# A change to a kernel

A Trainium2 kernel in raw Bass. Each change is traced through the code before it is run; then its result is given, and at the end why.

## The inputs

From the reference program:

~~~python
D_MODEL = 1024
BATCH = 1
SEQ = 1024
DEPTH = 1
DEC_BATCH = 8
DEC_SEQ = 1
PAST_LEN = 1024
PAGE_SIZE = 128
HEAD_DIM = 64
MIX_W = D_MODEL
RET_W = MIX_W // 2
ATT_W = MIX_W - RET_W
H_RET = RET_W // HEAD_DIM
H_ATT = ATT_W // HEAD_DIM
PROJ_SPLITS = [RET_W, 2 * RET_W, 3 * RET_W, 4 * RET_W, 4 * RET_W + ATT_W, 4 * RET_W + 2 * ATT_W]
N_PROJ = 4 * RET_W + 3 * ATT_W
RET_CHUNK = 128
DIL_BRANCHES = ((128, 1), (512, 4), (2048, 16))
MAX_WINDOW = 2048
N_KEYS = 128
N_EXPERTS = N_KEYS * N_KEYS
PEER_HEADS = 8
PEER_QDIM = 128
PEER_HALF = PEER_QDIM // 2
PEER_TOPK = 16
PEER_BLOCK = 128
EPS = 1e-6
F32 = jnp.float32
kernel_name = "hymba_retention_dilated_peer_step"
_drawn_inputs = setup_inputs
def setup_inputs(seed: int = 0) -> dict:
    key = jax.random.key(seed)
    ks = jax.random.split(key, 20)
    win = min(MAX_WINDOW, PAST_LEN)
    def nrm(k, shape, s):
        return jax.random.normal(k, shape, F32) * s
    return {
        "x_prompt": nrm(ks[0], (BATCH, SEQ, D_MODEL), 1.0),
        "x_sample": nrm(ks[1], (DEC_BATCH, DEC_SEQ, D_MODEL), 1.0),
        "c_prompt": nrm(ks[2], (BATCH, D_MODEL), 1.0),
        "c_sample": nrm(ks[3], (DEC_BATCH, D_MODEL), 1.0),
        "state_ret": nrm(ks[4], (DEPTH, DEC_BATCH, H_RET, HEAD_DIM, HEAD_DIM), 0.5),
        "cache_win_k": nrm(ks[5], (DEPTH, DEC_BATCH, win, H_ATT, HEAD_DIM), 1.0),
        "cache_win_v": nrm(ks[6], (DEPTH, DEC_BATCH, win, H_ATT, HEAD_DIM), 1.0),
        "w_ada": nrm(ks[7], (DEPTH, D_MODEL, 6 * D_MODEL), 0.5 * D_MODEL ** -0.5),
        "b_ada": nrm(ks[8], (DEPTH, 6 * D_MODEL), 0.02),
        "g_norm1": 1.0 + nrm(ks[9], (DEPTH, D_MODEL), 0.02),
        "w_in": nrm(ks[10], (DEPTH, D_MODEL, N_PROJ), D_MODEL ** -0.5),
        "g_qn": 1.0 + nrm(ks[11], (DEPTH, H_ATT, HEAD_DIM), 0.02),
        "g_kn": 1.0 + nrm(ks[12], (DEPTH, H_ATT, HEAD_DIM), 0.02),
        "g_ret": 1.0 + nrm(ks[13], (DEPTH, H_RET, HEAD_DIM), 0.02),
        "w_out": nrm(ks[14], (DEPTH, MIX_W, D_MODEL), MIX_W ** -0.5),
        "g_norm2": 1.0 + nrm(ks[15], (DEPTH, D_MODEL), 0.02),
        "w_pq": nrm(ks[16], (DEPTH, D_MODEL, PEER_HEADS * PEER_QDIM), D_MODEL ** -0.5),
        "sub_keys": nrm(ks[17], (DEPTH, PEER_HEADS, 2, N_KEYS, PEER_HALF), PEER_HALF ** -0.5),
        "peer_u": nrm(ks[18], (DEPTH, N_EXPERTS, D_MODEL), D_MODEL ** -0.5),
        "peer_v": nrm(ks[19], (DEPTH, N_EXPERTS, D_MODEL), PEER_HEADS ** -0.5),
    }
def setup_inputs(seed=0):
    import zlib
    import numpy as np
    out = dict(_drawn_inputs(seed))
    spreads = {}
    factors = {'g_norm1': 2.92, 'g_qn': 24.403, 'g_kn': 8.238, 'g_ret': 8.0, 'g_norm2': 22.192}
    for name, (base, spread) in spreads.items():
        noise = np.random.default_rng([zlib.crc32(name.encode()), seed]).standard_normal(out[name].shape)
        drawn = base * np.exp(spread * noise) if base else spread * noise
        out[name] = __import__('jax').numpy.asarray(drawn.astype(out[name].dtype))
    for name, factor in factors.items():
        out[name] = (out[name] * factor).astype(out[name].dtype)
    return out
~~~

## The kernel

This version passes the check below. Parts that the changes do not touch are left out, as marked.

~~~python
from contextlib import ExitStack
import numpy as np
import concourse.bass as bass
from concourse import mybir
F32 = mybir.dt.float32
U32 = mybir.dt.uint32
ALU = mybir.AluOpType
ACT = mybir.ActivationFunctionType
AX = mybir.AxisListType.X
ds = bass.ds
P = 128
D = 1024
KT = D // P
T = 1024 // P
# ... lines 15 to 17 left out
HD = 64
HW = H * HD
# ... lines 20 to 31 left out
HP = 8
TOPK = 16
NK = 128
SLOTS = HP * TOPK
# ... lines 36 to 41 left out
ADA_CHUNKS = 6 * D // ADA_COLS
def halves(keys):
    return [slice(0, 512), slice(512, keys)] if keys > 512 else [slice(0, keys)]
def build(nc, a):
    with ExitStack() as whole:
        def sem(name):
            return whole.enter_context(nc.semaphore(name))
        psA = whole.enter_context(nc.psum_tensor("pairA", [P, 1024], F32))
        psS = whole.enter_context(nc.psum_tensor("pairS", [P, 1024], F32))
        psT = whole.enter_context(nc.psum_tensor("pairT", [P, 1024], F32))
        psO = [whole.enter_context(nc.psum_tensor(f"bank{6 + i}", [P, 512], F32)) for i in range(2)]
        def keep(name, shape, dt=F32):
# ... lines 54 to 60 stand in the diff
        s_w = [sem(f"weights{i}") for i in range(NB)]
        s_x = sem("x_loaded")
        early = (w, s_w, x, s_x)
        with ExitStack() as before:
            wd = [before.enter_context(nc.sbuf_tensor(f"sb_wd{i}", [P, KT, 512], F32)) for i in range(WBUF)]
            xs = before.enter_context(nc.sbuf_tensor("sb_xs", [B, D], F32))
# ... lines 67 to 69 left out
            condition(nc, a, sem, psT, psO, ident, tabs, subk, sample)
            decode(nc, a, sem, psA, psS, psT, psO, ident, tabs, subk, sc_s, sample, early)
        layer(nc, a, sem, psA, psS, psT, psO, ident, tabs, subk, sc_s, early)
def condition(nc, a, sem, psT, psO, ident, tabs, subk, sample):
    ps = [psT[:, 0:512], psT[:, 512:1024]]
    with ExitStack() as ctx:
        def sb(name, shape, dt=F32):
            return ctx.enter_context(nc.sbuf_tensor("ad_" + name, shape, dt))
# ... lines 78 to 85 left out
        s_const = sem("ada_const_loaded")
# ... lines 87 to 98 left out
        def _(sp):
            sp.dma_start(cT[:], a["cT"]).then_inc(s_c, 16)
            sp.dma_start(ident[:], a["c_ident"]).then_inc(s_ident, 16)
            for c in range(ADA_CHUNKS):
                if c >= WBUF:
                    sp.wait_ge(s_adamm, c - WBUF + 1)
                sp.dma_start(w[c % WBUF][:], w_ada[:, :, c * 512:(c + 1) * 512]).then_inc(s_ada[c % WBUF], 16)
# ... lines 106 to 117 stand in the diff
            act.activation(cT[:], cT[:], ACT.Silu).then_inc(s_silu, 1)
            for c in range(ADA_CHUNKS):
                act.wait_ge(s_adamm, c + 1)
                if c >= 2:
                    act.wait_ge(s_adaT, c - 1)
                act.activation(arow[c % 2][0:NC9, :], ps[c % 2][0:NC9, :], ACT.Copy).then_inc(s_arow, 1)
        @block.tensor
        def _(pe):
            def turn_ada(c):
                pe.wait_ge(s_arow, c + 1)
                for m in range(4):
                    col = (c * 4 + m) * NC9
                    last = pe.transpose(psO[1][:, col:col + NC9], arow[c % 2][0:NC9, m * P:(m + 1) * P],
# ... lines 131 to 146 left out
        def _(dve):
            steps = [0]
            def step(ins):
                steps[0] += 1
# ... lines 151 to 157 stand in the diff
            for n, (sc, sh, gt) in enumerate(((1, 0, 2), (4, 3, 5))):
                gb = gnT[:, n, :].unsqueeze(2).to_broadcast([P, KT, NC9])
                step(dve.scalar_tensor_tensor(out=tabs[:, 3 * n, :, :], in0=sec[sc], scalar=1.0, in1=gb,
# ... lines 161 to 164 left out
def decode(nc, a, sem, psA, psT2, psT, psO, ident, tabs, subk, sc_s, sample, early):
    psS = [psA, psT2]
    ps = [psT[:, 0:512], psT[:, 512:1024]]
    BH = B * H
    ROWS_S = HP * B
# ... lines 170 to 172 left out
    with ExitStack() as ctx:
        def sb(name, shape, dt=F32):
            return ctx.enter_context(nc.sbuf_tensor("de_" + name, shape, dt))
        w, s_w, xs, s_xs = sample
        xns = sb("xns", [B, D])
        h2s = sb("h2s", [B, D])
        junk = h2s
        rows = sb("rows", [NC9, 3, D])
        gts = sb("gts", [B, D])
        h2sT = sb("h2sT", [P, KT, B])
        q_s = xns
        qT_s = sb("qT_s", [P, HP * (ROWS_S + B)])
        hTs = sb("hTs", [P, KT, B])
        mixs = sb("mixs", [B, D])
# ... lines 187 to 245 left out
        s_st = sem("sample_stored")
        s_ch = sem("sample_dve_step")
        s_sp = sem("sample_turns")
        s_sa = sem("sample_turns_copied")
# ... lines 250 to 257 left out
        def _(sp):
            def cache(n):
                if n >= KVBUF:
                    sp.wait_ge(s_kvu, n - KVBUF + 1)
                src = a["k_sel" if n < LOTS else "v_sel"][:, n % LOTS, :]
                sp.dma_start(kv[n % KVBUF][:], src).then_inc(s_kv[n % KVBUF], 16)
            for c in range(WBUF, LOADS):
                if c == WBUF:
                    for tile, name in smalls:
                        sp.dma_start(tile[:], a[name]).then_inc(s_ld, 16)
# ... lines 268 to 270 left out
                if c >= WBUF and c - WBUF < NPROJ:
                    sp.wait_ge(s_proj, c - WBUF + 1)
                elif c >= WBUF + NPROJ:
                    sp.wait_ge(s_wo, c - WBUF - NPROJ + 1)
# ... lines 275 to 280 left out
                sp.dma_start(w[c % WBUF][:], src).then_inc(s_w[c % WBUF], 16)
            w_next, s_w_next, x_next, s_x_next = early
            sp.dma_start(x_next[:], a["x_all"][0:P, :]).then_inc(s_x_next, 16)
            for i in range(NB):
                ks, at = slice(i * CK % KT, i * CK % KT + CK), ORDER[i * CK // KT] * HW
                sp.dma_start(w_next[i][:], w_in[:, ks, at:at + HW]).then_inc(s_w_next[i], 16)
        @block.gpsimd
        def _(pool):
            pool.memset(qT_s[:], 0.0).then_inc(s_z, 1)
# ... lines 290 to 296 left out
            pool.dma_start(a["wv_sample"], pj[:, 6, :]).then_inc(s_st, 16)
            pool.wait_ge(s_akn, 1)
            pool.dma_start(a["wk_sample"], pj[:, 5, :]).then_inc(s_st, 16)
            pool.wait_ge(s_state, 1)
            pool.dma_start(a["ret_sample"], s0[:].rearrange("p d e -> p (d e)")).then_inc(s_st, 16)
# ... lines 302 to 306 left out
            pool.dma_start(a["gt2_sample"], gts[:]).then_inc(s_st, 16)
            pool.dma_start(a["h2"][0:3, :].rearrange("(o r) n -> o r n", o=1), rows[B:NC9, :, :]).then_inc(s_st, 16)
            pool.wait_ge(s_h2, 2)
            pool.dma_start(a["x_mid"][T * P:T * P + B, :], xms[:]).then_inc(s_st, 16)
            pool.dma_start(a["h2"][T * P:T * P + B, :], h2s[:]).then_inc(s_st, 16)
            pool.wait_ge(s_st, 16 * STORES)
        @block.scalar
        def _(act):
            act.wait_ge(s_var, 1)
            act.activation(stB[:, 2:3], stB[:, 1:2], ACT.Sqrt).then_inc(s_std, 1)
            for c in range(NPROJ):
                act.wait_ge(s_proj, c + 1)
                act.activation(proj[:, c, :], ps[c % 2][0:B, :], ACT.Copy).then_inc(s_pc, 1)
            for n in range(4):
                act.wait_ge(s_rows, n + 1)
                if n < 3:
                    act.activation(rows[:, n, :], psS[n % 2][0:NC9, :], ACT.Copy).then_inc(s_rowc, 1)
                else:
                    act.activation(gts[:], psS[n % 2][0:B, :], ACT.Copy).then_inc(s_rowc, 1)
# ... lines 326 to 329 left out
            for e in range(2):
                rows_e = slice(e * HD, e * HD + HD)
                act.activation(qpad[rows_e, :].rearrange("p (i c) -> p i c", c=BH + 2)[:, :, e:e + 1],
                               psO[0][rows_e, 0:BH].rearrange("p (i e) -> p i e", e=2)[:, :, e:e + 1], ACT.Copy)\
# ... lines 334 to 339 left out
            act.activation(ppad[:].rearrange("p j (b c) -> p j b c", b=B)[:, :, :, 0:H],
                           psO[0][:, 0:2 * BH].rearrange("p (j b h) -> p j b h", j=2, b=B), ACT.Copy).then_inc(s_pp, 1)
# ... lines 342 to 346 left out
            act.activation(h2sT[:], psO[1][:, 0:KT * B].rearrange("p (k b) -> p k b", b=B), ACT.Copy).then_inc(s_sa, 1)
            act.wait_ge(s_sp, 2)
            act.activation(q_s[:], psS[1][0:B, :], ACT.Copy).then_inc(s_sa, 1)
            act.wait_ge(s_sp, 3)
# ... lines 351 to 357 stand in the diff
            pe.wait_ge(s_xn, 1)
            for k in range(KT):
                last = pe.transpose(psO[0][:, k * B:(k + 1) * B], xns[:, k * P:(k + 1) * P], ident[0:B, 0:B])
# ... lines 361 to 370 left out
            for n, sec_no in enumerate((2, 3, 4, 5)):
                if n >= 2:
                    pe.wait_ge(s_rowc, n - 1)
                for k in range(KT):
                    last = pe.transpose(psS[n % 2][0:NC9, k * P:(k + 1) * P], tabs[:, sec_no, k, :], ident[:])
                last.then_inc(s_rows, 1)
            pe.wait_ge(s_aq, 1)
            pe.transpose(psO[0][:, 0:BH], aq2[:].rearrange("p e d -> p (e d)"), ident[0:BH, 0:BH]).then_inc(s_aT, 1)
            pe.wait_ge(s_qp, 2)
            for n in range(LOTS):
                pe.wait_ge(s_kv[n % KVBUF], 16 * (n // KVBUF + 1))
                for j in range(2 * G):
                    i = n * 2 * G + j
                    last = pe.matmul(psO[1][0:BH, 0:NSEL], qpad[:, i * BH:(i + 1) * BH],
# ... lines 385 to 388 left out
            for j in range(2):
                last = pe.transpose(psO[0][:, j * BH:(j + 1) * BH], S[:, j * P:(j + 1) * P], ident[0:BH, 0:BH])
            last.then_inc(s_PT, 1)
            pe.wait_ge(s_pp, 1)
            for n in range(LOTS, 2 * LOTS):
                pe.wait_ge(s_kv[n % KVBUF], 16 * (n // KVBUF + 1))
                for m in range(4):
                    b, j = (n - LOTS) * 2 + m // 2, m % 2
                    last = pe.matmul(psO[1][0:BH, :], ppad[:, j, b * BH:(b + 1) * BH],
# ... lines 398 to 401 left out
            for k in range(KT):
                last = pe.transpose(psO[1][:, k * B:(k + 1) * B], mixs[:, k * P:(k + 1) * P], ident[0:B, 0:B])
# ... lines 404 to 406 left out
            for c in range(NPROJ, CHUNKS):
                pe.wait_ge(s_w[c % WBUF], 16 * (c // WBUF + 1))
                n = c - NPROJ
                for k in range(KT):
                    last = pe.matmul(psS[0][0:B, n * 512:(n + 1) * 512], mixTs[:, k, :], w[c % WBUF][:, k, :],
# ... lines 412 to 414 left out
            for k in range(KT):
                last = pe.transpose(psO[1][:, k * B:(k + 1) * B], h2s[:, k * P:(k + 1) * P], ident[0:B, 0:B])
            last.then_inc(s_sp, 1)
            pe.wait_ge(s_sa, 1)
            for half in range(2):
                c = CHUNKS + half
                pe.wait_ge(s_w[c % WBUF], 16 * (c // WBUF + 1))
                for k in range(KT):
                    last = pe.matmul(psS[1][0:B, half * 512:half * 512 + 512], h2sT[:, k, :], w[c % WBUF][:, k, :],
                                     start=(k == 0), stop=(k == KT - 1))
            last.then_inc(s_sp, 1)
            pe.wait_ge(s_sa, 2)
            for h in range(HP):
# ... lines 428 to 436 stand in the diff
            steps = [0]
            def step(ins):
                steps[0] += 1
                ins.then_inc(s_ch, 1)
                dve.wait_ge(s_ch, steps[0])
            def norm(src, n):
                step(dve.tensor_tensor_reduce(junk[:], src[:], src[:], 1.0, 0.0, ALU.mult, ALU.add, stB[:, 0:1]))
                dve.tensor_scalar(stB[:, 1:2], stB[:, 0:1], 1.0 / D, EPS, ALU.mult, ALU.add).then_inc(s_var, 1)
# ... lines 445 to 450 left out
            step(dve.tensor_tensor(hTs[:], psO[0][:, 0:KT * B].rearrange("p (k b) -> p k b", b=B),
# ... lines 452 to 455 left out
            qk = pj[:, 4:6, :]
            step(dve.tensor_tensor(sq[:], qk, qk, ALU.mult))
# ... lines 458 to 461 left out
            step(dve.tensor_tensor(qk, qk, st[:, 6:8].unsqueeze(2).to_broadcast([BH, 2, HD]), ALU.mult))
            dve.tensor_tensor(qk, qk, gqk[:], ALU.mult).then_inc(s_akn, 1)
# ... lines 464 to 510 left out
            dve.tensor_copy(mixTs[:], psO[1][:, 0:KT * B].rearrange("p (k b) -> p k b", b=B)).then_inc(s_mTc, 1)
# ... lines 512 to 519 left out
def layer(nc, a, sem, psA, psS, psT, psO, ident, tabs, subk, sc_s, early):
# ... lines 521 to 524 left out
    ROWS_S = HP * B
# ... lines 526 to 562 left out
    with ExitStack() as ctx:
        def sb(name, shape, dt=F32):
            return ctx.enter_context(nc.sbuf_tensor("pr_" + name, shape, dt))
# ... lines 566 to 570 left out
        h2b = kTva[:, 0:B * D].rearrange("p (b d) -> p b d", b=B)
# ... lines 572 to 582 left out
        qk = sb("qk", [P, 2 * HW])
        rows4 = sb("rows4", [P, 4, HW])
        gt1row = rows4[:, 0:2, :].rearrange("p a c -> p (a c)")
# ... lines 586 to 590 left out
        sp = [sb(f"sp{i}", [P, 1024]) for i in range(2)]
        pt = sb("pt", [P, 1024])
        st = sb("st", [P, 64])
        ss, var, std, rstd = (st[:, i:i + 1] for i in range(4))
# ... lines 595 to 597 left out
        mu = st[:, 32:40]
        st16 = sb("st16", [P, 4, 16])
        ssq, varq, stdq, rstdq = (st16[:, i, :] for i in range(4))
# ... lines 601 to 607 stand in the diff
        cand = sb("cand", [P, TOPK, TOPK])
        hit = cand
        top = sb("top", [P, 3, TOPK])
# ... lines 611 to 622 left out
        expert_s = sb("expert_s", [ROWS_S, TOPK])
        delta_s = sb("delta_s", [ROWS_S, TOPK])
        gate_s = sb("gate_s", [ROWS_S, TOPK])
        gsum_s = sb("gsum_s", [ROWS_S, 2])
# ... lines 627 to 630 left out
        gt2s, xmid_s, y_s = x[0:B, :], sp[0][0:B, :], sp[1][0:B, :]
        yT = qk[:].rearrange("p (k i) -> p k i", k=KT)
        staged = sp[1][:].rearrange("p (u c) -> p u c", u=2)
        hTB = sp[0][:].rearrange("p (k i) -> p k i", k=KT)
        def x_of(t):
            return pt if t in SECOND else x
        def hT_of(t):
            return hTB if t in SECOND else hT[:]
        def qk_of(t):
            return raw[:, 0:2, :].rearrange("p a c -> p (a c)") if t in SECOND else qk[:]
        def rows_of(t):
            return raw[:, 2:6, :] if t in SECOND else rows4[:]
        s_const = sem("layer_const_loaded")
# ... lines 644 to 657 left out
        s_T = sem("turned_in_psum")
# ... lines 659 to 673 left out
        s_mix = sem("mixed")
        s_xm = sem("x_mid_chunk")
        s_h2 = sem("h2_ready")
# ... lines 677 to 686 stand in the diff
        s_g = [sem(f"gathered{i}") for i in range(RING)]
        s_ge = sem("gates_exp")
# ... lines 689 to 693 left out
        s_free = sem("ring_free")
        s_y = sem("peer_summed")
# ... lines 696 to 702 stand in the diff
        s_gts = sem("sample_gates")
        s_xs = sem("sample_experts_stored")
# ... lines 705 to 719 left out
        def parts_of(t):
            return [slice(0, min(512, keys_of(t)))] + ([slice(512, keys_of(t))] if t >= 4 else [])
        block = ctx.enter_context(nc.Block())
        @block.sync
        def _(spq):
            def chunk(t, c):
# ... lines 726 to 728 left out
                n, ks = c // 4, slice(c % 4 * CK, c % 4 * CK + CK)
# ... lines 730 to 737 left out
            def load_x(t):
                if t in SECOND:
                    spq.wait_ge(s_h2, t - 1)
                elif t >= 1:
                    spq.wait_ge(s_T, 14 * (t - 1) + 12)
                spq.dma_start(x_of(t)[:], a["x_all"][t * P:(t + 1) * P, :]).then_inc(s_x, 16)
            def load_rows(t):
                if own(t):
                    spq.wait_ge(s_gated, t + 1)
                    spq.dma_start(gt1row, a["h2"][0:1, :].to_broadcast([P, D])).then_inc(s_rows, 16)
                    spq.dma_start(b2row, a["h2"][2:3, :].to_broadcast([P, D])).then_inc(s_rows, 16)
                spq.wait_ge(s_pv, t * H + H)
                spq.dma_start(sp[0][:], a["x_all"][t * P:(t + 1) * P, :]).then_inc(s_rows, 16)
                spq.dma_start(pt[:], a["h2"][1:2, :].to_broadcast([P, D])).then_inc(s_rows, 16)
            def store_keys(t):
                spq.wait_ge(s_qkn, t + 1)
                spq.dma_start(a["wk_prompt"][t * P:(t + 1) * P, :], qk_of(t)[:, HW:2 * HW]).then_inc(s_owk, 16)
# ... lines 755 to 771 stand in the diff
                    if c < n:
                        chunk(t, c)
                    elif t + 1 < T:
                        chunk(t + 1, c - n)
            for tile, src in consts:
                spq.dma_start(tile[:], src).then_inc(s_const, 16)
            spq.dma_start(gqT[:], a["g_qk"][0:1, 0:HW].rearrange("o (g p) -> p (o g)", p=P),
                          allow_slow_non_contiguous=True).then_inc(s_const, 16)
            spq.wait_ge(s_init, 3)
            spq.dma_start(gretT[0:HD, :], a["g_ret_rows"][0:1, :].rearrange("o (h d) -> d (o h)", d=HD),
                          allow_slow_non_contiguous=True).then_inc(s_const, 16)
            for t in range(T):
# ... lines 784 to 790 left out
                        store_values(t + 1)
                else:
# ... lines 793 to 805 stand in the diff
            spq.wait_ge(s_state, T)
            ret = a["ret_prompt"].rearrange("(g e d) f -> e d g f", e=2, d=HD)
# ... lines 808 to 814 stand in the diff
            spq.dma_start(gt2s, a["gt2_sample"]).then_inc(s_ws, 16)
            spq.dma_start(xmid_s, a["x_mid"][T * P:T * P + B, :]).then_inc(s_ws, 16)
            for b in range(B):
                row = a["h2"][T * P + b:T * P + b + 1, :].to_broadcast([P, D])
# ... lines 819 to 823 left out
            for dst, name in ((expT_f, "expert_s"), (gateT, "gate_s")):
                for h in range(HP):
# ... lines 826 to 828 left out
            spq.wait_ge(s_out, T + 1)
            spq.dma_start(a["y_sample"], y_s).then_inc(s_ys, 16)
            spq.wait_ge(s_owk, 16 * T)
            spq.wait_ge(s_oret, 32)
            spq.wait_ge(s_ys, 16)
            spq.wait_ge(s_st, 16 * T)
        @block.gpsimd
        def _(pool):
# ... lines 837 to 849 left out
            pool.wait_ge(s_xl, 32 * HP)
# ... lines 851 to 857 left out
        def _(act):
            def front():
                for t in range(T):
# ... lines 861 to 873 left out
                    def queries(t):
                        act.wait_ge(s_T, 14 * t + 14)
                        act.activation(qT[:].rearrange("p h i -> p (h i)"), psT[:], ACT.Copy).then_inc(s_TA, 1)
                    def second(i):
                        if t in FIRST:
                            p = FIRST[t]
                            act.wait_ge(s_pjB, NPROJ * p + i + 1)
                            if i == 1:
                                act.wait_ge(s_owk, 16 * t)
                            if i < 6:
                                act.activation(raw[:, i, :], psO[1][:], ACT.Silu if i == 5 else ACT.Copy).then_inc(s_evB, 1)
                            else:
                                act.activation(staged[:, 1, :], psO[1][:], ACT.Copy).then_inc(s_av, 1)
                                act.activation(va[:, t + 1, :].rearrange("p (h e) -> p h e", e=VA)[:, :, 0:HD],
                                               psO[1][:].rearrange("p (h d) -> p h d", d=HD), ACT.Copy).then_inc(s_evB, 1)
                    def turned_aqk():
                        if t == 0:
                            act.wait_ge(s_const, 16 * (len(consts) + 2))
                            act.wait_ge(s_init, 3)
                        act.wait_ge(s_T, 14 * t + 1)
                        for g in range(G):
                            act.activation(aqT[:, g, :], psT[:, g * P:(g + 1) * P], ACT.Identity, scale=gqT[:, g:g + 1])
                        act.activation(kT[:, :, t * P:(t + 1) * P],
                                       psT[:, 512:1024].rearrange("p (g i) -> p g i", g=G), ACT.Copy).then_inc(s_TA, 1)
                    def turned_rqk():
                        act.wait_ge(s_T, 14 * t + 2)
                        act.activation(turned[:, 0:2].rearrange("p a g i -> p (a g i)"), psT[:], ACT.Copy).then_inc(s_TA, 1)
# ... lines 901 to 903 left out
                    if own(t):
# ... lines 905 to 924 left out
                        act.activation(rows4[:, 2, :], psS[:, 0:512], ACT.Copy).then_inc(s_evA, 1)
# ... lines 926 to 931 left out
                        act.activation(rows4[:, 3, :], psS[:, 512:1024], ACT.Silu).then_inc(s_evA, 1)
# ... lines 933 to 935 left out
                        act.activation(staged[:, 0, :], psS[:, 0:512], ACT.Copy).then_inc(s_av, 1)
                        act.activation(va[:, t, :].rearrange("p (h e) -> p h e", e=VA)[:, :, 0:HD],
                                       psS[:, 0:512].rearrange("p (h d) -> p h d", d=HD), ACT.Copy).then_inc(s_evA, 1)
# ... lines 939 to 955 left out
                    act.wait_ge(s_T, 14 * t + 12)
# ... lines 957 to 964 left out
                    act.wait_ge(s_T, 14 * t + 13)
                    act.activation(hT[:].rearrange("p k i -> p (k i)"), psT[:], ACT.Copy).then_inc(s_TA, 1)
                    for j in range(2):
                        yield mark(t, 39 + j // 2)
                        act.wait_ge(s_pj, PROJ0[t + 1])
                        act.activation(sp[1][:, j * 512:(j + 1) * 512], psS[:, j * 512:(j + 1) * 512],
                                       ACT.Copy).then_inc(s_q, 1)
# ... lines 972 to 974 left out
            def scores_out(n):
                act.wait_ge(s_sc, n + 1)
                if n >= 1:
                    act.wait_ge(s_scu, n)
                act.activation(sc[:], psO[0][:, 0:2 * NK], ACT.Copy).then_inc(s_scc, 1)
# ... lines 980 to 1018 left out
        def _(pe):
# ... lines 1020 to 1047 left out
            def front():
                for t in range(T):
                    rows = rows_of(t)
                    rv, kw = rows[:, 2, :], rows[:, 1, :]
                    def turn_queries(t):
                        pe.wait_ge(s_q, 2 * t + 2)
                        turn(sp[1], 0, KT).then_inc(s_T, 1)
                    def turn_qk():
                        pe.wait_ge(s_qkn, t + 1)
                        turn(qk_of(t), 0, KT).then_inc(s_T, 1)
                    def turn_rqk():
# ... lines 1059 to 1063 left out
                        turn(rows[:, 0:2, :].rearrange("p a c -> p (a c)"), 0, KT).then_inc(s_T, 1)
# ... lines 1065 to 1143 left out
                    last.then_inc(s_T, 1)
# ... lines 1145 to 1151 left out
                    def turn_probs(h):
# ... lines 1153 to 1157 left out
                        turn(sp[h % 2], 0, t + 1).then_inc(s_T, 1)
                    def weighted(h):
                        pe.wait_ge(s_PT, t * H + h + 1)
                        out = psO[1][:, h * VA:(h + 1) * VA] if h < H - 1 else psT[:, 0:VA]
                        for k in range(t + 1):
                            last = pe.matmul(out, pt[:, k * P:(k + 1) * P],
# ... lines 1164 to 1177 left out
                    turn(x, 0, KT).then_inc(s_T, 1)
# ... lines 1179 to 1186 left out
                    turn(h2[t % 2], 0, KT).then_inc(s_T, 1)
                    for k in range(KT):
                        yield mark(t, 34 + k // 2)
                        if k == 0:
                            pe.wait_ge(s_TA, 5 * t + 4)
                            pe.wait_ge(s_xm, 2 * t + 2)
                        across(t, 1, k, hT)
                    if t not in SECOND or t == T - 1:
                        yield mark_queries(t)
                        turn_queries(t)
            def peer_scores(n):
# ... lines 1198 to 1204 stand in the diff
            for n in range(AHEAD):
                peer_scores(n)
            for n in range(N):
                t, h = n // HP, n % HP
                for q in range(GROUPS):
                    if q == 0 and h == 0 and t >= 1:
                        pe.wait_ge(s_yT, t)
                        for k in range(KT):
                            last = pe.transpose(psA[:, k * P:(k + 1) * P], yT[:, k, :], ident[:])
                        last.then_inc(s_yb, 1)
                        pe.wait_ge(s_out, t)
                    pe.wait_ge(s_dg, n * GROUPS + q + 1)
                    for s in range(q * GRP, q * GRP + GRP):
                        for k in range(KT):
                            last = pe.matmul(psA[:, k * P:(k + 1) * P],
                                             ring[s % RING][:, D + k * P:D + (k + 1) * P], ident[:],
# ... lines 1221 to 1227 left out
            for k in range(KT):
                last = pe.transpose(psA[:, k * P:(k + 1) * P], yT[:, k, :], ident[:])
            last.then_inc(s_yb, 1)
            for b in range(B):
                pe.wait_ge(s_dgs, b + 1)
                for half in range(2):
                    last = pe.matmul(psS[0:B, half * 512:half * 512 + 512], coef[:, b, :],
                                     ring[b][:, D + half * 512:D + half * 512 + 512],
# ... lines 1236 to 1238 left out
        def _(dve):
            steps = [0]
            def step(ins):
                steps[0] += 1
                ins.then_inc(s_ch, 1)
                dve.wait_ge(s_ch, steps[0])
# ... lines 1245 to 1249 left out
            def front():
                for t in range(T):
# ... lines 1252 to 1256 left out
                    def squares_qk():
                        step(dve.tensor_tensor(pt[:], qkt, qkt, ALU.mult))
                        step(dve.tensor_reduce(ssq, heads(pt[:]), AX, ALU.add))
# ... lines 1260 to 1269 left out
                    if own(t):
                        tiles = (t, t + 1) if t in FIRST else (t,)
                        yield when(t, 0)
                        for v in tiles:
                            dve.wait_ge(s_x, 16 * v + 16)
                            step(dve.tensor_tensor_reduce(sp[0][:], x_of(v)[:], x_of(v)[:], 1.0, 0.0, ALU.mult, ALU.add,
                                                          ssx[v - t]))
                            dve.tensor_scalar(varx[v - t], ssx[v - t], 1.0 / D, EPS, ALU.mult, ALU.add).then_inc(s_varx, 1)
# ... lines 1278 to 1282 left out
                        if t == 0:
                            dve.wait_ge(s_const, 16 * (len(consts) + 2))
                            step(dve.reciprocal(qst[:], wend[:]))
                            step(dve.tensor_scalar(qst[:], qst[:], HD ** -0.5, None, ALU.mult))
                            step(dve.tensor_scalar(mask[:], mask[:], 0.0, None, ALU.is_gt))
# ... lines 1288 to 1294 stand in the diff
                        squares_qk()
                        yield mark_read(t, 2)
                        dve.wait_ge(s_pj, PROJ0[t] + 3)
                        weigh_rows(rqw, psS[:, 0:512], qst).then_inc(s_evD, 1)
# ... lines 1299 to 1301 left out
                        weigh_rows(kw, psS[:, 512:1024], wend).then_inc(s_evD, 1)
# ... lines 1303 to 1312 left out
                    dve.tensor_tensor(pt[:].rearrange("p (h i) -> p h i", h=H), psS[:].rearrange("p (h i) -> p h i", h=H),
                                      mask[:].unsqueeze(1).to_broadcast([P, H, P]), ALU.mult).then_inc(s_sT, 1)
                    def att_max(h):
                        dve.wait_ge(s_S, t * H + h + 1)
                        if h >= 2:
                            dve.wait_ge(s_T, 14 * t + 3 + h - 1)
                        off = (T - 1 - t) * P
                        step(dve.tensor_tensor_reduce(sp[h % 2][:, 0:keys], psS[:, 0:keys], dist[:, off:off + keys],
                                                      2.0 ** -(h + 1), LOWEST, ALU.add, ALU.max, nmax[:, h:h + 1]))
                        dve.tensor_scalar(nmax[:, h:h + 1], nmax[:, h:h + 1], -1.0, None, ALU.mult).then_inc(s_nm, 1)
                    def att_weigh(h):
                        if h >= 1:
                            dve.wait_ge(s_pv, t * H + h)
                        dve.wait_ge(s_T, 14 * t + 3 + h + 1)
                        off = (T - 1 - t) * P
                        dve.tensor_tensor(pt[:, 0:keys], psT[:, 0:keys], count[:, off:off + keys], ALU.mult)\
                           .then_inc(s_PT, 1)
                    def ret_out():
                        dve.wait_ge(s_T, 14 * t + 3)
# ... lines 1332 to 1355 left out
                    def deviation():
                        step(dve.tensor_tensor(pt[:, 0:HW], osb, osb, ALU.mult))
                        step(dve.tensor_reduce(ssq[:, 0:H], heads(pt[:, 0:HW]), AX, ALU.add))
# ... lines 1359 to 1385 left out
                    for n, (h, m) in enumerate(((0, H - 1), (H - 1, 1))):
                        o = (psO[1] if n == 0 else psT)[:, 0:m * VA].rearrange("p (h e) -> p h e", e=VA)
                        rd = rden[:, h:h + m]
                        step(dve.reciprocal(rd.unsqueeze(2), o[:, :, HD:VA]))
                        last = dve.tensor_tensor(x[:].rearrange("p (h c) -> p h c", h=H)[:, h:h + m, HD:2 * HD],
                                                 o[:, :, 0:HD], rd.unsqueeze(2).to_broadcast([P, m, HD]), ALU.mult)
# ... lines 1392 to 1417 stand in the diff
                step(dve.max(m[:, 0:8], values))
                step(dve.match_replace(work[0:r, 0:n], m[:, 0:8], values, LOWEST))
# ... lines 1420 to 1423 left out
            def choose(part, r, scores, delta, expert_f):
                if part in (1, 2):
                    c = part - 1
                    best8(r, top[0:r, c, :], pos[0:r, c, :], scores[:, c * NK:(c + 1) * NK], NK)
                    next8(r, top[0:r, c, :], pos[0:r, c, :], NK)
# ... lines 1429 to 1445 left out
                if part == 7:
                    step(dve.tensor_scalar(delta[:], top[0:r, 2, :], top[0:r, 2, 0:1], None, ALU.subtract))
                    step(dve.scalar_tensor_tensor(out=expert_f[:], in0=pick[0:r, 0, :], scalar=float(NK),
# ... lines 1449 to 1473 left out
            for n in range(N):
                t, h, u = n // HP, n % HP, n % 2
                restart()
                for q in range(GROUPS):
                    for s in range(q * GRP, q * GRP + GRP):
                        r = s % RING
                        dve.wait_ge(s_g[r], (n * (TOPK // RING) + s // RING) * 16 + 16)
                        last = dve.tensor_tensor_reduce(ring[r][:, 0:D], ring[r][:, 0:D], h2[t % 2][:], 1.0, 0.0,
                                                        ALU.mult, ALU.add, dot[:, s:s + 1])
                    last.then_inc(s_dot, 1)
                    if q == 0 and h == 0 and t >= 1:
                        dve.wait_ge(s_free, n * GROUPS)
                        if t + 1 < T and own(t + 1):
# ... lines 1487 to 1501 stand in the diff
                        choose(q, ROWS_S, sc_s, delta_s, expert_s)
                        if q == GROUPS - 1:
# ... lines 1504 to 1509 left out
                    pace.upto(n * GROUPS + q)
            restart()
# ... lines 1512 to 1520 stand in the diff
                    if b == 0:
                        dve.wait_ge(s_h2b, 16 * B)
                    dve.tensor_tensor_reduce(ring[b][:, 0:D], ring[b][:, 0:D], h2b[:, b, :], 1.0, 0.0,
                                             ALU.mult, ALU.add, dot[:, b:b + 1]).then_inc(s_dot, 1)
                if b == 0:
                    dve.wait_ge(s_xl, 32 * HP)
# ... lines 1527 to 1533 left out
            step(dve.tensor_tensor(y_s, psS[0:B, :], gt2s, ALU.mult))
            dve.tensor_tensor(y_s, y_s, xmid_s, ALU.add).then_inc(s_out, 1)
# ... lines 1536 to 1617 left out
~~~

## The check

Each version is built for the chip and then run in the instruction-level simulator with its race detector on. The run must end, and the outputs must be finite and agree with the reference within bounds. A version can fail by a data race, a semaphore race, a deadlock, NaN or inf, wrong values, a read of memory that it has not written, or a refusal by the build. The simulator fills memory that was never written with NaN and refuses most reads of bytes that still belong to an earlier tile.

## Change 1, to the kernel above

~~~diff
--- before.py
+++ after.py
@@ -54,7 +54,7 @@
             return whole.enter_context(nc.sbuf_tensor("sb_" + name, shape, dt))
         ident = keep("ident", [P, P])
         tabs = keep("tabs", [P, 6, KT, NC9])
-        subk = keep("subk", [P, HP, 2 * NK])
+        subk = keep("subk", [P, HP, NK])
         sc_s = keep("sc_s", [HP * B, 2 * NK])
         w = [keep(f"w{i}", [P, CK, 512]) for i in range(NB)]
         x = keep("x", [P, D])
@@ -106,12 +106,14 @@
                 if c == 2:
                     sp.dma_start(badaT[:], a["b_adaT"]).then_inc(s_const, 16)
                     sp.dma_start(gnT[:], a["gnT"]).then_inc(s_const, 16)
-                    sp.dma_start(subk[:], a["subk"]).then_inc(s_const, 16)
+                    for e in range(2):
+                        half = slice(e * HD, e * HD + HD)
+                        sp.dma_start(subk[half], a["subk"][half, :, e * NK:(e + 1) * NK]).then_inc(s_const, 16)
             wd, s_wd, xs, s_xs = sample
             sp.dma_start(xs[:], a["x_sample"]).then_inc(s_xs, 16)
             for c in range(WBUF):
                 sp.dma_start(wd[c][:], w_in[:, :, c * HW:(c + 1) * HW]).then_inc(s_wd[c], 16)
-            sp.wait_ge(s_const, 48)
+            sp.wait_ge(s_const, 64)
         @block.scalar
         def _(act):
             act.wait_ge(s_c, 16)
@@ -151,7 +153,7 @@
                 ins.then_inc(s_chain, 1)
                 dve.wait_ge(s_chain, steps[0])
             dve.wait_ge(s_adaT, ADA_CHUNKS)
-            dve.wait_ge(s_const, 48)
+            dve.wait_ge(s_const, 64)
             step(dve.tensor_tensor(mod[:], psO[1][:, 0:48 * NC9].rearrange("p (m c) -> p m c", c=NC9),
                                    badaT[:].unsqueeze(2).to_broadcast([P, 48, NC9]), ALU.add))
             sec = [mod[:, s * KT:(s + 1) * KT, :] for s in range(6)]
@@ -351,7 +353,7 @@
             act.activation(qT_s[:].rearrange("p (h c) -> p h c", h=HP)[:, :, 0:B],
                            psO[1][:, 0:HP * B].rearrange("p (h b) -> p h b", b=B), ACT.Copy).then_inc(s_sa, 1)
             act.wait_ge(s_sp, 4)
-            act.activation(sc_s[:], psS[1][0:ROWS_S, 0:2 * NK], ACT.Copy).then_inc(s_sa, 1)
+            act.activation(sc_s[:].rearrange("p (e c) -> p e c", e=2), psS[1][0:ROWS_S, :].rearrange("p (e c) -> p e c", e=2)[:, :, 0:NK], ACT.Copy).then_inc(s_sa, 1)
             act.wait_ge(s_sa, 4)
         @block.tensor
         def _(pe):
@@ -428,9 +430,11 @@
                 last = pe.transpose(psO[1][:, h * B:(h + 1) * B], q_s[:, h * P:(h + 1) * P], ident[0:B, 0:B])
             last.then_inc(s_sp, 1)
             pe.wait_ge(s_sa, 3)
-            for h in range(HP):
-                last = pe.matmul(psS[1][0:ROWS_S, 0:2 * NK], qT_s[:, h * ROWS_S:(h + 1) * ROWS_S],
-                                 subk[:, h, :], start=(h == 0), stop=(h == HP - 1))
+            for e in range(2):
+                half = slice(e * HD, e * HD + HD)
+                for h in range(HP):
+                    last = pe.matmul(psS[1][0:ROWS_S, e * 512:e * 512 + NK], qT_s[half, h * ROWS_S:(h + 1) * ROWS_S],
+                                     subk[half, h, :], start=(h == 0), stop=(h == HP - 1))
             last.then_inc(s_sp, 1)
         @block.vector
         def _(dve):
@@ -601,7 +605,7 @@
         iota = sb("iota", [P, TOPK])
         ring = [sb(f"ring{i}", [P, 2 * D]) for i in range(RING)]
         h2 = [sb(f"h2_{i}", [P, D]) for i in range(2)]
-        xmid = sb("xmid", [P, D])
+        xmid = [sb(f"xmid{i}", [P, D]) for i in range(2)]
         qT = sb("qT", [P, HP, P])
         sc = sb("sc", [P, 2 * NK])
         work = sb("work", [P, 256])
@@ -677,10 +681,10 @@
         s_q = sem("queries_copied")
         s_owk = sem("stored_wk")
         s_owv = sem("stored_wv")
-        s_oxm = sem("stored_x_mid")
         s_oret = sem("stored_state")
         s_ch = sem("dve_step")
         s_sc = sem("peer_scores")
+        s_half = sem("peer_scores_first_half")
         s_scc = sem("peer_scores_copied")
         s_scu = sem("peer_scores_used")
         s_top = sem("experts_chosen")
@@ -696,7 +700,6 @@
         s_yT = sem("peer_sum_copied")
         s_yb = sem("peer_sum_turned_back")
         s_out = sem("y_ready")
-        s_xmid = sem("x_mid_loaded")
         s_st = sem("y_stored")
         s_tops = sem("sample_experts_chosen")
         s_ges = sem("sample_gates_exp")
@@ -755,17 +758,9 @@
             def store_values(t):
                 spq.wait_ge(s_av, t + 1)
                 spq.dma_start(a["wv_prompt"][t * P:(t + 1) * P, :], staged[:, 0 if own(t) else 1, :]).then_inc(s_owv, 16)
-            def store_mid(t):
-                spq.wait_ge(s_xm, 2 * t + 2)
-                spq.dma_start(a["x_mid"][t * P:(t + 1) * P, :], qk[:]).then_inc(s_oxm, 16)
-            def load_mid(t):
-                spq.wait_ge(s_oxm, 16 * (t + 1))
-                if t >= 1:
-                    spq.wait_ge(s_st, 16 * t)
-                spq.dma_start(xmid[:], a["x_mid"][t * P:(t + 1) * P, :]).then_inc(s_xmid, 16)
             def store_y(t):
                 spq.wait_ge(s_out, t + 1)
-                spq.dma_start(a["y_prompt"][t * P:(t + 1) * P, :], xmid[:]).then_inc(s_st, 16)
+                spq.dma_start(a["y_prompt"][t * P:(t + 1) * P, :], xmid[t % 2][:]).then_inc(s_st, 16)
             def chunks(t, lo, hi):
                 for c in range(lo, hi):
                     n = CHUNK0[t + 1] - CHUNK0[t]
@@ -793,13 +788,10 @@
                     store_keys(t)
                 if t >= 2:
                     store_y(t - 2)
-                if t >= 1:
-                    load_mid(t - 1)
                 load_rows(t)
                 if t + 1 < T and own(t + 1):
                     load_x(t + 1)
                 chunks(t, late + NB, late + 8 + NB)
-                store_mid(t)
                 if t + 2 in SECOND:
                     load_x(t + 2)
                 chunks(t, late + 8 + NB, late + 16 + NB)
@@ -808,7 +800,6 @@
             for e in range(2):
                 spq.dma_start(ret[e], state[e * HD:(e + 1) * HD, :, e * HD:(e + 1) * HD]).then_inc(s_oret, 16)
             store_y(T - 2)
-            load_mid(T - 1)
             spq.wait_ge(s_q, 2 * T)
             spq.wait_ge(s_TA, 5 * T)
             spq.wait_ge(s_owv, 16 * T)
@@ -1198,7 +1189,10 @@
                 pe.wait_ge(s_TA, 5 * (n // HP) + 5)
                 if n >= 1:
                     pe.wait_ge(s_scc, n)
-                pe.matmul(psO[0][:, 0:2 * NK], qT[:, n % HP, :], subk[:, n % HP, :],
+                pe.matmul(psO[0][:, 0:NK], qT[0:HD, n % HP, :], subk[0:HD, n % HP, :],
+                          start=True, stop=True).then_inc(s_half, 1)
+                pe.wait_ge(s_half, n + 1)
+                pe.matmul(psO[0][:, NK:2 * NK], qT[HD:P, n % HP, :], subk[HD:P, n % HP, :],
                           start=True, stop=True).then_inc(s_sc, 1)
             pace = Pace(front())
             pace.upto(-1)
@@ -1288,7 +1282,9 @@
                         for j in range(2):
                             yield mark_read(t, j)
                             if j == 0 and t >= 1:
-                                dve.wait_ge(s_oxm, 16 * t)
+                                dve.wait_ge(s_owk, 16 * t)
+                            if j == 0 and t >= 3:
+                                dve.wait_ge(s_yb, t - 2)
                             dve.wait_ge(s_pj, PROJ0[t] + j + 1)
                             dve.tensor_copy(qk[:, j * HW:(j + 1) * HW], psS[:, j * HW:(j + 1) * HW]).then_inc(s_evD, 1)
                         dve.wait_ge(s_evD, 4 * EV[t] + 2)
@@ -1392,26 +1388,24 @@
                         if n == 0:
                             step(last)
                     last.then_inc(s_mix, 1)
+                    xm = xmid[t % 2]
                     for j in range(2):
                         yield mark(t, 30 + j // 2)
                         c = slice(j * 512, (j + 1) * 512)
                         if j == 0:
                             dve.wait_ge(s_rows, ROWS0[t + 1])
-                            dve.wait_ge(s_owk, 16 * t + 16)
-                            if t >= 1:
-                                dve.wait_ge(s_oxm, 16 * t)
                             if t >= 2:
-                                dve.wait_ge(s_yb, t - 1)
+                                dve.wait_ge(s_st, 16 * (t - 1))
                         dve.wait_ge(s_pj, PROJ0[t + 1] - 2)
-                        step(dve.tensor_tensor(qk[:, c], psS[:, c], gt1row[:, c], ALU.mult))
-                        dve.tensor_tensor(qk[:, c], qk[:, c], sp[0][:, c], ALU.add).then_inc(s_xm, 1)
+                        step(dve.tensor_tensor(xm[:, c], psS[:, c], gt1row[:, c], ALU.mult))
+                        dve.tensor_tensor(xm[:, c], xm[:, c], sp[0][:, c], ALU.add).then_inc(s_xm, 1)
                     dve.wait_ge(s_xm, 2 * t + 2)
-                    step(dve.tensor_tensor_reduce(sp[0][:], qk[:], qk[:], 1.0, 0.0, ALU.mult, ALU.add, ss))
+                    step(dve.tensor_tensor_reduce(sp[0][:], xm[:], xm[:], 1.0, 0.0, ALU.mult, ALU.add, ss))
                     dve.tensor_scalar(var, ss, 1.0 / D, EPS, ALU.mult, ALU.add).then_inc(s_var, 1)
                     yield mark(t, 32)
                     dve.wait_ge(s_std, 3 * t + 3)
                     step(dve.reciprocal(rstd, std))
-                    step(dve.scalar_tensor_tensor(out=h2[t % 2][:], in0=qk[:], scalar=rstd, in1=pt[:],
+                    step(dve.scalar_tensor_tensor(out=h2[t % 2][:], in0=xm[:], scalar=rstd, in1=pt[:],
                                                   op0=ALU.mult, op1=ALU.mult))
                     dve.tensor_tensor(h2[t % 2][:], h2[t % 2][:], b2row, ALU.add).then_inc(s_h2, 1)
             def best8(r, m, ix, values, n):
@@ -1487,15 +1481,16 @@
                             dve.wait_ge(s_T, 14 * (t + 1) + 1)
                             dve.wait_ge(s_owk, 16 * (t + 2))
                         else:
-                            dve.wait_ge(s_oxm, 16 * (t + 1))
+                            dve.wait_ge(s_T, 14 * t + 1)
+                            dve.wait_ge(s_owk, 16 * (t + 1))
                         dve.tensor_tensor(yT, psA[:].rearrange("p (k i) -> p k i", k=KT),
                                           tabs[:, 5, :, B:B + 1].to_broadcast([P, KT, P]), ALU.mult).then_inc(s_yT, 1)
                     if n + 2 < N:
                         choose_next(q, n + 2)
                     if q == 0 and h == 0 and t >= 1:
-                        dve.wait_ge(s_xmid, 16 * t)
                         dve.wait_ge(s_yb, t)
-                        dve.tensor_tensor(xmid[:], psA[:], xmid[:], ALU.add).then_inc(s_out, 1)
+                        y = xmid[(t - 1) % 2]
+                        dve.tensor_tensor(y[:], psA[:], y[:], ALU.add).then_inc(s_out, 1)
                     if q == 4 and n + 1 < N:
                         gates(n + 1)
                     if n == N - 2:
@@ -1512,9 +1507,9 @@
             dve.wait_ge(s_free, N * GROUPS)
             dve.tensor_tensor(yT, psA[:].rearrange("p (k i) -> p k i", k=KT),
                               tabs[:, 5, :, B:B + 1].to_broadcast([P, KT, P]), ALU.mult).then_inc(s_yT, 1)
-            dve.wait_ge(s_xmid, 16 * T)
             dve.wait_ge(s_yb, T)
-            dve.tensor_tensor(xmid[:], psA[:], xmid[:], ALU.add).then_inc(s_out, 1)
+            y = xmid[(T - 1) % 2]
+            dve.tensor_tensor(y[:], psA[:], y[:], ALU.add).then_inc(s_out, 1)
             for b in range(B + 1):
                 if b < B:
                     dve.wait_ge(s_g[b], N * (TOPK // RING) * 16 + 16)
~~~

### Trace

1. The diff in order.
   - `subk` goes from `[P, HP, 2*NK]` to `[P, HP, NK]`.
   - Its load in `condition` becomes two half loads, and `s_const` targets go from 48 to 64.
   - `sc_s` is copied from two column ranges of `psS[1]`.
   - The decode score matmuls split into two groups of contraction 64, in two banks.
   - `xmid` becomes two tiles.
   - `s_oxm`, `s_xmid`, `store_mid` and `load_mid` go, and `s_half` comes.
   - `store_y` reads `xmid[t % 2]`.
   - `peer_scores` splits into two matmuls in bank `psO[0]`.
   - Waits before the writes of `qk` and `yT` change.
   - x_mid is computed in `xm` instead of `qk`, and the final sum is added in place.

2. Space. `subk` loses 8*128*4 = 4096 bytes per partition. The second `xmid` adds 1024*4 = 4096 bytes. In `layer` the two cancel exactly; in `condition` and `decode` there is only a saving. No new refusal for space follows.

3. The `subk` load. Half 0 writes partitions 0-63 from columns 0-127, and half 1 writes partitions 64-127 from columns 128-255. Every byte of the new tile is written. The DMAs on `s_const` are `badaT`, `gnT` and two halves: 4*16 = 64. Both waits ask for 64, which only full completion of all four can give. The old product used 128 rows with 256 columns. The split is equal to it only if the off-diagonal blocks were zero. The host array is not printed, but the key shape (two sub-key sets, `PEER_HALF` = 64) calls for exactly this block form.

4. Decode scores. For e = 0 the operands sit at partitions 0-63 and the output at columns 0-127 of `psS[1]`. For e = 1 they sit at partitions 64-127 and the output at columns 512-639. `qT_s[half, h*64:(h+1)*64]` and `subk[half, h, :]` start on the same partition. Can the two row tiles collide? A bank is 512 fp32 columns, so they write different banks, and the Trainium skill's PSUM page forbids different row tiles only within one bank. Each group has its own `start` at h = 0, in its own bank, so neither clears the other's bits. The old q data in those banks was read before `s_sa` reached 2, and PE waits for 3.

5. The copy of `sc_s`. The input view is [64, 2, 512] cut to [64, 2, 128], and the output [64, 2, 128]. The shapes agree and only written columns are read. `s_sp` rises on the last matmul of e = 1; the TensorE page states that matmuls complete in program order, so e = 0 has landed too.

6. `peer_scores`. Here both halves do write one bank, at columns 0-127 and 128-255, from row tiles 0 and 64. Does something keep them apart? The first increments `s_half`, and `pe.wait_ge(s_half, n + 1)` stands before the second. For n = 0 the value is 1, for n = 63 it is 64; only PE increments it. The second `start=True` clears bits of the bank, not data, so columns 0-127 survive. The next first half waits for `s_scc` n, after ACT has read the bank. This hazard was real, and the wait removes it.

7. `xmid` reuse. Front t writes `xmid[t % 2]`, last used by tile t-2. It waits `s_st >= 16*(t-1)`: t = 2 gives 16 (store 0), t = 7 gives 96 (stores 0-5). Could a later store fill the count? `store_y(t-1)` waits for `s_out` t, which DVE raises at n = 8t. Peer tile t uses `h2` of front t, so front t and its wait stand earlier in DVE's queue. The counts are unambiguous.

8. Could that wait hang? `store_y(t-2)` needs `s_out` t-1, raised at n = 8(t-1). On SP it stands before `load_rows(t)`, whose `s_rows` DVE already waits for at the same place. The removed `s_yb >= t-1` wait also placed this code after n = 8(t-1). No cycle is added.

9. In-place sum. At n = 8t, `y = xmid[(t-1) % 2]` holds x_mid of tile t-1, fully written and waited through `s_xm`. Front t uses the other slot, and front t+1 waits for store t-1. The last sum uses `xmid[1]` for tile 7. The transposes into `psA` are covered by `s_yb`.

10. `qk` and `yT`, which share bytes. An own tile t now waits `s_owk >= 16*t`, so all earlier key stores are done, and `s_yb >= t-2`. At t = 4, the first own tile from 3 on, that is 2, raised after the yT of n = 16. The PE reads of an older `qk` by `turn_qk` precede the `s_T` waits DVE took in the attention of that tile. A yT written in a later phase is followed by DVE's own `s_yb` wait before y is added. For the write of yT with t+1 not own, `s_T >= 14*t+1` and `s_owk >= 16*(t+1)` cover the transpose and the store of tile t.

11. Can different increments meet `s_owk >= 16*(t+1)`? If t+1 is in `SECOND`, `store_keys(t+1)` might be issued before DVE reaches this wait; formerly front t waited `s_owk >= 16*t+16`, and that wait is gone. Both stores come from SP, and completion is not FIFO per issuing engine by the DMA page. Whether `s_qkn` for t+1 fires before n = 8t depends on the left-out marks and `Pace`. It stays a possible semaphore race, not shown by printed lines. Store t is issued in front t, most of a peer phase earlier, so values would very likely be right.

12. The ACT readers. `raw[:, 1]` is rewritten only after `s_owk >= 16*t`, and store t starts only after DVE's own wait for 16*t. That count stays clear.

13. Removed SP waits. `store_mid(t)` stood before `load_x(t+2)`, which itself waits `s_h2 >= t+1`, stronger than `s_xm`. `load_mid(T-1)` stood before the loads of `xmid_s` into `sp[0]`; `s_TA >= 5*T` remains, and the last query copy follows h2 of tile 7 and so DVE's reads of `sp[0]`. The prompt rows of `a["x_mid"]` are no longer read; sample rows are still written in `decode`.

14. Weighing. One doubt remains, the `s_owk` count of step 11, and it hangs on an unseen schedule. The riskiest new access is the pair of row tiles in `psO[0]`, closed by `pe.wait_ge(s_half, n + 1)`; the reuse of `xmid` is closed by `dve.wait_ge(s_st, 16 * (t - 1))`. The forecast is a pass, with a semaphore race as the likeliest failure.

Verdict before the run: it passes the check (chance of passing: 70 in 100).

### Result

The version passed the check.

## Why change 1 passed

A near version failed with a data race:

~~~text
PsumBankConflict: PSUM bank conflict (core 0): PE WRITE(pairS) and the earlier PE WRITE(pairS) both use PSUM bank 2, partitions 0-31, and nothing orders them: the earlier instruction is PE instruction #355 and engine PE is only synchronized with PE instructions through #347. PSUM collision: two Tensor Engine matmuls from different row tiles (stationary operands at SBUF partitions 0 and 64, tiling mode 64x64) write the same PSUM bank quadrant (partitions 0-63 and 0-63) without ordering. The PE array runs different row tiles of one tiling mode concurrently; on trn2 this is NRT error 1004 (PSUM_COLLISION) at 4 or more fp32 columns per matmul and silently wrong sums at 1-2 columns.
[cut]
~~~

From that version to this one:

~~~diff
--- before.py
+++ after.py
@@ -354,5 +354,5 @@
                            psO[1][:, 0:HP * B].rearrange("p (h b) -> p h b", b=B), ACT.Copy).then_inc(s_sa, 1)
             act.wait_ge(s_sp, 4)
-            act.activation(sc_s[:], psS[1][0:ROWS_S, 0:2 * NK], ACT.Copy).then_inc(s_sa, 1)
+            act.activation(sc_s[:].rearrange("p (e c) -> p e c", e=2), psS[1][0:ROWS_S, :].rearrange("p (e c) -> p e c", e=2)[:, :, 0:NK], ACT.Copy).then_inc(s_sa, 1)
             act.wait_ge(s_sa, 4)
         @block.tensor
@@ -434,5 +434,5 @@
                 half = slice(e * HD, e * HD + HD)
                 for h in range(HP):
-                    last = pe.matmul(psS[1][0:ROWS_S, e * NK:(e + 1) * NK], qT_s[half, h * ROWS_S:(h + 1) * ROWS_S],
+                    last = pe.matmul(psS[1][0:ROWS_S, e * 512:e * 512 + NK], qT_s[half, h * ROWS_S:(h + 1) * ROWS_S],
                                      subk[half, h, :], start=(h == 0), stop=(h == HP - 1))
             last.then_inc(s_sp, 1)
@@ -685,4 +685,5 @@
         s_ch = sem("dve_step")
         s_sc = sem("peer_scores")
+        s_half = sem("peer_scores_first_half")
         s_scc = sem("peer_scores_copied")
         s_scu = sem("peer_scores_used")
@@ -1189,9 +1190,9 @@
                 if n >= 1:
                     pe.wait_ge(s_scc, n)
-                for e in range(2):
-                    half = slice(e * HD, e * HD + HD)
-                    last = pe.matmul(psO[0][:, e * NK:(e + 1) * NK], qT[half, n % HP, :], subk[half, n % HP, :],
-                                     start=True, stop=True)
-                last.then_inc(s_sc, 1)
+                pe.matmul(psO[0][:, 0:NK], qT[0:HD, n % HP, :], subk[0:HD, n % HP, :],
+                          start=True, stop=True).then_inc(s_half, 1)
+                pe.wait_ge(s_half, n + 1)
+                pe.matmul(psO[0][:, NK:2 * NK], qT[HD:P, n % HP, :], subk[HD:P, n % HP, :],
+                          start=True, stop=True).then_inc(s_sc, 1)
             pace = Pace(front())
             pace.upto(-1)
~~~

The riskiest point is the score product, now split by contraction half. The old form was one matmul over all 128 rows per head. The two halves start at SBUF partitions 0 and 64, so they are different row tiles. The Trainium skill's PSUM page states the deciding rule: different row tiles may not write one PSUM bank at the same time, and software must keep them apart. Program order on PE is not enough.

In `decode`, `psS[1]` is `pairS`. The near version wrote `e * NK:(e + 1) * NK`, so both halves fell in columns 0-255 of one bank. Its message names `pairS`, bank 2, row tiles 0 and 64 and output partitions 0-63, which fits `psS[1][0:ROWS_S, ...]` with `ROWS_S` = 64. The passing version writes `e * 512:e * 512 + NK`, so the second half lands in the next bank, and the `sc_s` copy gathers both ranges.

`peer_scores` carried the same hazard in `psO[0]`. There one bank is kept, and `pe.wait_ge(s_half, n + 1)` orders the halves on the first matmul's completion. The printed part of the message does not name this place, and a version with only that wait missing is not run. By the skill page the near version's collision would also harm a chip run; that too is not run.

The trace in hindsight. Steps 4 and 6 decided it: separate banks in `decode`, and a completion wait inside the one bank of `peer_scores`. Recounted: four DMAs give 64 on `s_const`; `subk` sheds 4096 bytes per partition and the second `xmid` adds 4096; `s_st` targets are 16 at t = 2 and 96 at t = 7.

Step 3 inferred the block form of `a["subk"]` from the key shapes, since the host array is not printed; the matching values support it. Step 11 left the count `s_owk >= 16*(t+1)` open because marks and `Pace` are left out. The pass shows no race reported there in the simulator, and says nothing about the chip. Steps 10 and 13 also lean partly on left-out lines.

To carry over. When a matmul is split into contraction halves at SBUF partitions 0 and 64, check that the two row tiles write different PSUM banks or bank quadrants, or that the second comes behind a wait or an explicit drain that covers the first's completion.
